# A change to a kernel

A Trainium2 kernel in raw Bass. Each change is traced through the code before it is run; then its result is given, and at the end why.

## The inputs

From the reference program:

~~~python
D_MODEL = 1024
BATCH = 1
SEQ = 256
DEPTH = 2
DEC_BATCH = 1
DEC_SEQ = 64
PAST_LEN = 512
CHUNK = 64
POOL_WINDOWS = (2, 4, 8, 16)
N_POOL_GROUPS = len(POOL_WINDOWS)
POOL_GW = D_MODEL // N_POOL_GROUPS
POOL_BUF = max(POOL_WINDOWS) - 1
WINDOW = 128
N_BACK = WINDOW // CHUNK
HEAD_DIM = 64
N_HEADS = D_MODEL // HEAD_DIM
N_KV_HEADS = 4
GROUP = N_HEADS // N_KV_HEADS
D_FF = 7 * D_MODEL // 2
N_EXPERTS = 8
TOP_K = 2
PLE_DIM = 256
EPS = 1e-6
N_A = DEPTH // 2
N_B = DEPTH - N_A
N_DENSE = (DEPTH + 1) // 2
N_MOE = DEPTH // 2
NEG = -1e30
kernel_name = 'yoco_pool_swa_sink_stream_step'
_drawn_inputs = setup_inputs
def setup_inputs(seed: int = 0) -> dict:
    key = jax.random.key(seed)
    ks = iter(jax.random.split(key, 40))
    f32 = jnp.float32
    def nrm(shape, scale=1.0):
        return jax.random.normal(next(ks), shape, f32) * scale
    kv_buf = _kv_buf_len()
    kvw = N_KV_HEADS * HEAD_DIM
    qw = N_HEADS * HEAD_DIM
    return {
        'x_prompt': nrm((BATCH, SEQ, D_MODEL)),
        'x_sample': nrm((DEC_BATCH, DEC_SEQ, D_MODEL)),
        'state_pool': nrm((N_A, DEC_BATCH, POOL_BUF, D_MODEL)),
        'cache_k': nrm((DEC_BATCH, kv_buf, N_KV_HEADS, HEAD_DIM)),
        'cache_v': nrm((DEC_BATCH, kv_buf, N_KV_HEADS, HEAD_DIM)),
        'p_prompt': nrm((DEPTH, BATCH, SEQ, PLE_DIM)),
        'p_sample': nrm((DEPTH, DEC_BATCH, DEC_SEQ, PLE_DIM)),
        'g_mix': 1.0 + nrm((DEPTH, D_MODEL), 0.05),
        'g_ffn': 1.0 + nrm((DEPTH, D_MODEL), 0.05),
        'g_ple': 1.0 + nrm((DEPTH, D_MODEL), 0.05),
        'g_kv': 1.0 + nrm((D_MODEL,), 0.05),
        'g_final': 1.0 + nrm((D_MODEL,), 0.05),
        'w_pool': nrm((N_A, N_POOL_GROUPS, POOL_GW, POOL_GW), POOL_GW ** -0.5),
        'pool_scale': 1.0 + nrm((N_A, D_MODEL), 0.1),
        'w_q': nrm((N_B, D_MODEL, qw), D_MODEL ** -0.5),
        'b_q': nrm((N_B, qw), 0.02),
        'w_k': nrm((D_MODEL, kvw), D_MODEL ** -0.5),
        'b_k': nrm((kvw,), 0.02),
        'w_v': nrm((D_MODEL, kvw), D_MODEL ** -0.5),
        'b_v': nrm((kvw,), 0.02),
        'w_o': nrm((N_B, qw, D_MODEL), qw ** -0.5),
        'sinks': nrm((N_B, N_HEADS), 0.5),
        'w1_dense': nrm((N_DENSE, D_MODEL, D_FF), D_MODEL ** -0.5),
        'w3_dense': nrm((N_DENSE, D_MODEL, D_FF), D_MODEL ** -0.5),
        'w2_dense': nrm((N_DENSE, D_FF, D_MODEL), D_FF ** -0.5),
        'w_router': nrm((N_MOE, D_MODEL, N_EXPERTS), D_MODEL ** -0.5),
        'b_router': nrm((N_MOE, N_EXPERTS), 0.01),
        'w1_moe': nrm((N_MOE, N_EXPERTS, D_MODEL, D_FF), D_MODEL ** -0.5),
        'w3_moe': nrm((N_MOE, N_EXPERTS, D_MODEL, D_FF), D_MODEL ** -0.5),
        'w2_moe': nrm((N_MOE, N_EXPERTS, D_FF, D_MODEL), D_FF ** -0.5),
        'w_ple_proj': nrm((DEPTH, PLE_DIM, D_MODEL), PLE_DIM ** -0.5),
        'w_ple_gate': nrm((DEPTH, D_MODEL, D_MODEL), D_MODEL ** -0.5),
    }
def setup_inputs(seed=0):
    import zlib
    import numpy as np
    out = dict(_drawn_inputs(seed))
    spreads = {}
    factors = {'g_ple': 2.957, 'b_q': 8.0, 'b_k': 3.053, 'sinks': 34.518, 'b_router': 4.858, 'b_v': 2.674}
    for name, (base, spread) in spreads.items():
        noise = np.random.default_rng([zlib.crc32(name.encode()), seed]).standard_normal(out[name].shape)
        drawn = base * np.exp(spread * noise) if base else spread * noise
        out[name] = __import__('jax').numpy.asarray(drawn.astype(out[name].dtype))
    for name, factor in factors.items():
        out[name] = (out[name] * factor).astype(out[name].dtype)
    return out
~~~

## The kernel

This version passes the check below. Parts that the changes do not touch are left out, as marked.

~~~python
import concourse.bass as bass
from concourse import mybir
from contextlib import ExitStack
F32 = mybir.dt.float32
F32R = mybir.dt.float32r
BF16 = mybir.dt.bfloat16
I32 = mybir.dt.int32
U32 = mybir.dt.uint32
ALU = mybir.AluOpType
ACT = mybir.ActivationFunctionType
AX = mybir.AxisListType
P = 128
D, TP, TS = 1024, 256, 64
T = TP + TS
KC = D // P
FF = 3584
FC = FF // P
NE = 8
# ... lines 19 to 26 left out
UNIT, NRAW, NSPL = 2048, 6, 3
# ... lines 28 to 38 left out
NBK = 7
SEQ = [("g", 0), ("u", 0)]
for _b in range(1, NBK):
    SEQ += [("g", _b), ("u", _b), ("d", _b - 1)]
SEQ += [("d", NBK - 1)]
NU = 2 * len(SEQ)
POS = {s: 2 * n for n, s in enumerate(SEQ)}
QBANK = (4, 6, 4, 6)
# ... lines 47 to 53 stand in the diff
NBACK = NU - 20
assert NU % NRAW == 0 and NU % NSPL == 0 and NRAW % NSPL == 0
RND = NU // NRAW
def build(nc, A):
    ctx = ExitStack()
    with ctx:
        def sb(name, shape, dt=F32):
            return ctx.enter_context(nc.sbuf_tensor("s_" + name, shape, dt))
        def sem(name):
            return ctx.enter_context(nc.semaphore(name))
        PS = ctx.enter_context(nc.psum_tensor("PS", [P, 8, 512], F32))
        raw = sb("raw", [P, NRAW, UNIT])
        Sh, Sl = sb("Sh", [P, NSPL, UNIT], F32R), sb("Sl", [P, NSPL, UNIT], F32R)
# ... lines 67 to 70 left out
        hT = sb("hT", [P, KC, T])
# ... lines 72 to 74 left out
        std = sb("std", [P, T])
        rstd = sb("rstd", [P, T])
        spare = sb("spare", [P, 16])
        eps = sb("eps", [P, 1])
        ones = sb("ones", [P, P])
        ident = sb("ident", [P, P])
        tri = sb("tri", [P, P])
# ... lines 82 to 88 stand in the diff
        trib = sb("trib", [P, P], BF16)
        valid = sb("valid", [P, 3, NE])
        sinks = sb("sinks", [P, 40])
        st = sb("st", [P, 50])
        lg = sb("lg", [P, 3, NE])
        top = sb("top", [P, 3, NE])
        topi = sb("topi", [P, 3, NE], U32)
        rt = sb("rt", [P, 3, 4])
# ... lines 97 to 106 left out
        sn, gs = sb("sn", [P, 2]), sb("gs", [P, 1])
        ix, ixn, ixs = sb("ix", [P, 1], U32), sb("ixn", [P, 1], U32), sb("ixs", [P, 1], U32)
# ... lines 109 to 122 left out
        tail, head = view(G, 7 * D + 8 * BAND, 4 * TS, 4), view(G, 7 * D + 8 * BAND + 4 * TS, 16)
# ... lines 124 to 132 left out
        def squared(k):
            return sq3 if k < 5 else hT
        NKEY = TP + 128 + TS
# ... lines 136 to 151 left out
        x_loaded = [sem("x_loaded0"), sem("x_loaded1")]
        rows_loaded = [sem(f"rows_loaded{t}") for t in range(3)]
        g_loaded, ssq_ready, std3_ready, hrows_ready = sem("g_loaded"), sem("ssq_ready"), sem("std3_ready"), sem("hrows_ready")
        built, inv_ready, head_ready, bands, band_done = sem("built"), sem("inv_ready"), sem("head_ready"), sem("bands"), sem("band_done")
        vec_loaded, small_loaded, hist_loaded, p_loaded, cache_loaded = (sem(n) for n in (
            "vec_loaded", "small_loaded", "hist_loaded", "p_loaded", "cache_loaded"))
        raw_loaded = [sem(f"raw_loaded{s}") for s in range(NRAW)]
        pool_stored, kv_stored, y_stored = sem("pool_stored"), sem("kv_stored"), sem("y_stored")
        hi_ready, lo_ready, unit_done = sem("hi_ready"), sem("lo_ready"), sem("unit_done")
        slots_freed = sem("slots_freed")
        half_done, part_done, kv_left = sem("half_done"), sem("part_done"), sem("kv_left")
        consts, chain = sem("consts"), sem("chain")
        sq_ready, stat_done, std_ready, x_ready = sem("sq_ready"), sem("stat_done"), sem("std_ready"), sem("x_ready")
        sum_ready, sgr_ready, gm_ready, gsc_ready, kvs_ready, qs_ready = (sem(n) for n in ("sum_ready", "sgr_ready", "gm_ready", "gsc_ready", "kvs_ready", "qs_ready"))
        h_ready, hh_ready, hl_ready = sem("h_ready"), sem("hh_ready"), sem("hl_ready")
        ph_ready, pl_ready = sem("ph_ready"), sem("pl_ready")
        silu_done, gu_ready, gh_ready, gl_ready = sem("silu_done"), sem("gu_ready"), sem("gh_ready"), sem("gl_ready")
        eple_ready, sig_ready = sem("eple_ready"), sem("sig_ready")
        k_ready, vT_ready, vt_done, v_ready, q_ready = (sem(n) for n in ("k_ready", "vT_ready", "vt_done", "v_ready", "q_ready"))
# ... lines 171 to 176 stand in the diff
        ixs_ready, ixn_ready, empty_ready = sem("ixs_ready"), sem("ixn_ready"), sem("empty_ready")
        rows_stored, xrow_loaded, ix_ready, sn_ready, fetch_begun = sem("rows_stored"), sem("xrow_loaded"), sem("ix_ready"), sem("sn_ready"), sem("fetch_begun")
        msilu_done, gum_ready, t_done, th_ready, tl_ready = (sem(n) for n in ("msilu_done", "gum_ready", "t_done", "th_ready", "tl_ready"))
        P_ready, gath_done, xh_ready, xl_ready, slots_done, gs_ready = (sem(n) for n in (
            "P_ready", "gath_done", "xh_ready", "xl_ready", "slots_done", "gs_ready"))
        y_ready, y_summed, y_back, yT_done, y_added, stepped = (sem(n) for n in (
            "y_ready", "y_summed", "y_back", "yT_done", "y_added", "stepped"))
        number_ready, number_done, number_taken = sem("number_ready"), sem("number_done"), sem("number_taken")
        rs_ready, yfirst_ready, ysecond_ready = sem("rs_ready"), sem("yfirst_ready"), sem("ysecond_ready")
        PT_ready, yh_ready, yl_ready, scat_done, gate_ready, gpart_ready = (sem(n) for n in (
# ... lines 187 to 189 left out
        def _(sp):
# ... lines 191 to 200 left out
            def expert(e, n, r=0):
                load(Q_MOE + n, A["w_moe"][bass.ds(e * NU + n, 1)].rearrange("a p n -> p (a n)"), r)
            for t in range(3):
                r = TS if t == 2 else P
# ... lines 205 to 215 left out
            sp.dma_start(br[:, :], A["br"]).then_inc(small_loaded, 16)
            sp.dma_start(sinks[:, :], A["sinks"]).then_inc(small_loaded, 16)
            sp.dma_start(wr[:, :, :], A["w_router"].rearrange("(k p) n -> p k n", p=P)).then_inc(small_loaded, 16)
# ... lines 219 to 243 left out
            for t in range(3):
                r = TS if t == 2 else P
# ... lines 246 to 250 left out
            with sp.Fori(0, m * NE + (NE - 1)) as i:
                for n in range(NRAW, NU):
                    expert(i % NE, n, i * RND)
                for n in range(NRAW):
                    load(Q_MOE + NU + n, A["w_moe"][bass.ds(((i + 1) % NE) * NU + n, 1)].rearrange("a p n -> p (a n)"), i * RND)
            last = m * (NE * RND) + (NE - 1) * RND
            for n in range(NRAW, NU):
                expert(NE - 1, n, last)
                if n == NBACK - 4:
                    sp.wait_ge(y_summed, m * (16 * NE) + (64 + 16 * (NE - 1)))
                    for t in range(3):
                        r = TS if t == 2 else P
                        sp.dma_start(yback[0:r, t, :], y_dram[P * t:P * t + r, :]).then_inc(y_back, 16)
            for n in range(4):
                load(Q_MOE + NU + n, A["w_trunk"][Q_MOE + n], last)
            for t in range(3):
                r = TS if t == 2 else P
# ... lines 268 to 275 left out
        def _(pool):
            pool.memset(ones[:, :], 1.0).then_inc(consts, 1)
            pool.memset(eps[:, :], EPS).then_inc(consts, 1)
            pool.iota(iota_i[:, :], pattern=[[1, 16]], base=1, channel_multiplier=0).then_inc(consts, 1)
            pool.dma_start(hrows[TS:TS + HIST, 2, :], A["hist"]).then_inc(hist_loaded, 16)
# ... lines 281 to 285 left out
            pool.wait_ge(consts, 3)
            pool.affine_select(out=ident[:, :], in_=ones[:, :], compare_op=ALU.is_equal, fill=0.0, base=0,
                               pattern=[[-1, P]], channel_multiplier=1).then_inc(consts, 1)
# ... lines 289 to 300 left out
            pool.iota(iota[:, :], pattern=[[1, T]], base=0, channel_multiplier=0,
                      allow_small_or_imprecise_dtypes=True).then_inc(consts, 1)
            pool.iota(slot[:, :], pattern=[[0, 1]], base=0, channel_multiplier=1,
                      allow_small_or_imprecise_dtypes=True).then_inc(consts, 1)
            pool.iota(tg[:, :, 0], pattern=[[0, 3]], base=0, channel_multiplier=1,
                      allow_small_or_imprecise_dtypes=True).then_inc(consts, 1)
            pool.iota(tg[:, :, 1], pattern=[[P, 3]], base=-T, channel_multiplier=0,
                      allow_small_or_imprecise_dtypes=True).then_inc(consts, 1)
            pool.wait_ge(consts, 4)
            pool.affine_select(out=tri[:, :], in_=ones[:, :], compare_op=ALU.is_gt, fill=0.0, base=0,
                               pattern=[[1, P]], channel_multiplier=-1).then_inc(consts, 1)
            pool.memset(valid[:, :, :], 1.0).then_inc(consts, 1)
            pool.memset(onesb[:, :], 1.0).then_inc(consts, 1)
            pool.wait_ge(consts, 11)
            pool.tensor_copy(trib[:, :], tri[:, :]).then_inc(consts, 1)
            pool.wait_ge(consts, 12)
            pool.memset(valid[TS:P, 2, :], 0.0).then_inc(consts, 1)
            pool.wait_ge(consts, 13)
            pool.memset(lg[:, :, :], 0.0).then_inc(consts, 1)
            pool.wait_ge(hrows_ready, 3)
            pool.dma_start(A["pool_prompt"], hrows[P - HIST:P, 1, :]).then_inc(pool_stored, 16)
            pool.dma_start(A["pool_sample"], hrows[TS - HIST:TS, 2, :]).then_inc(pool_stored, 16)
            pool.wait_ge(unit_done, Q_PROJ + 1)
            pool.memset(xrow, 0.0).then_inc(consts, 1)
            pool.wait_ge(consts, NCONST + 2)
# ... lines 326 to 329 left out
            def gather_rows(count):
                pool.wait_ge(ix_ready, count)
                pool.sem_inc(fetch_begun, 1)
                pool.indirect_dma_start(xrow, None, rows_dram, bass.IndirectOffsetOnAxis(ix[:, 0:1], 0)).then_inc(xrow_loaded, 16)
# ... lines 334 to 346 left out
            with pool.Fori(0, m * NE + (NE - 1)) as i:
# ... lines 348 to 352 left out
                pool.indirect_dma_start(y_dram, bass.IndirectOffsetOnAxis(ixs[:, 0:1], 0), yrow, None,
                                        compute_op=ALU.add).then_inc(y_summed, 16)
        @block.scalar
        def _(act):
# ... lines 357 to 360 left out
            def hi(q, r=0):
# ... lines 362 to 364 left out
                for o in (0, UNIT // 2):
                    nc.scalar.activation(Sh[:, q % NSPL, o:o + UNIT // 2], raw[:, q % NRAW, o:o + UNIT // 2], ACT.Copy).then_inc(hi_ready, 1)
            tables = [0]
            def table(f):
                tables[0] += 1
                nc.scalar.activation(spare[:, tables[0]:tables[0] + 1], eps[:, :], f)
# ... lines 371 to 374 left out
            def root(k):
                act.wait_ge(stat_done, k + 1)
                nc.scalar.activation(std[:, :], PS[:, STATB[k], 0:T], ACT.Sqrt, bias=eps[:, :], scale=1.0 / D).then_inc(std_ready, 1)
            def root_columns(k):
                act.wait_ge(stat_done, k + 1)
                nc.scalar.activation(stdc[:, 0:2], PS[:, STATB[k], 0:2], ACT.Sqrt, bias=eps[:, :], scale=1.0 / D)
                nc.scalar.activation(stdc[0:TS, 2:3], PS[0:TS, STATB[k], 2:3], ACT.Sqrt, bias=eps[0:TS, :], scale=1.0 / D).then_inc(std_ready, 1)
            def weighted(g, k, c0, c1):
                out = hT if k == 4 else xw
                for c in range(c0, c1):
                    act.wait_ge(x_ready, KC * (k - 1) + c + 1)
                    nc.scalar.activation(out[:, c, :], xT[:, c, :], ACT.Copy, scale=vec[:, g, c:c + 1]).then_inc(h_ready, 1)
            def high_g(s, g, k, c0=0, c1=KC):
                for c in range(c0, c1):
                    act.wait_ge(x_ready, KC * (k - 1) + (c | (k == 1)) + 1)
                    nc.scalar.activation(operand(Ah, s, c), xT[:, c, :], ACT.Copy, scale=vec[:, g, c:c + 1]).then_inc(hh_ready, 1)
            act.wait_ge(consts, 2)
# ... lines 392 to 399 left out
            for c in range(KC):
                act.wait_ge(band_done, c + 1)
                nc.scalar.activation(Ah3[:, c, :], PS[:, c, 0:T], ACT.Copy).then_inc(hh_ready, 1)
# ... lines 403 to 413 left out
            def high_gu(d, src):
                o = GUOFF[d]
                nc.scalar.activation(view(Ah, o, 2 * T), src, ACT.Copy).then_inc(gh_ready, 1)
# ... lines 417 to 444 left out
            nc.scalar.activation(view(Ah, PA[0], 2 * T), pT[:, :], ACT.Copy).then_inc(ph_ready, 1)
            def embedding(layer, q, n):
# ... lines 447 to 451 left out
                nc.scalar.activation(ep3s[layer][:, c, :], PS[:, EBANK[n] if layer else c, 0:T], ACT.Copy).then_inc(eple_ready, 1)
            def gate_phase(layer, k, s, g, q, r, ahead):
# ... lines 454 to 460 left out
                table(ACT.Sqrt)
# ... lines 462 to 475 left out
                if layer:
# ... lines 477 to 479 left out
                    table(ACT.Sqrt)
                    root_columns(k + 1)
                    act.wait_ge(rs_ready, 2)
                    for t in range(3):
                        r = TS if t == 2 else P
                        act.wait_ge(hrow_done, 7 + t)
                        nc.scalar.activation(yrows[0:r, t, 0:512], PS[0:r, t, :], ACT.Copy, scale=rsc[0:r, t:t + 1]).then_inc(yfirst_ready, 1)
# ... lines 487 to 490 left out
            table(ACT.Sqrt)
# ... lines 492 to 503 left out
            for a in range(2):
                nc.scalar.activation(kTt[:, a, 0:TP], hT[:, a, 0:TP], ACT.Identity, bias=vec[:, B_K, a:a + 1])
                nc.scalar.activation(kTt[:, a, TP + 128:NKEY], hT[:, a, TP:T], ACT.Identity,
                                     bias=vec[:, B_K, a:a + 1]).then_inc(k_ready, 1)
            act.wait_ge(kvs_ready, 2)
            for a in range(2):
                nc.scalar.activation(vT[:, a, :], hT[:, 2 + a, :], ACT.Identity, bias=vec[:, B_V, a:a + 1]).then_inc(vT_ready, 1)
            hi(Q_V + 3)
            act.wait_ge(p_loaded, 32)
            nc.scalar.activation(view(Ah, PA[1], 2 * T), pT[:, :], ACT.Copy).then_inc(ph_ready, 1)
            def query(u):
                act.wait_ge(qs_ready, u + 1)
                for c in (2 * u, 2 * u + 1):
                    nc.scalar.activation(qT[:, c, :], hT[:, 4 + 2 * (u % 2) + c % 2, :], ACT.Identity, bias=vec[:, B_Q, c:c + 1]).then_inc(q_ready, 1)
                if u < 3:
                    hi(Q_Q + u + 3)
            def exps(j):
# ... lines 521 to 525 left out
                for h in range(2):
                    nc.scalar.activation(pp[:, b0 + h, 0:256], PS[:, b0 + h, 0:256], ACT.Exp, scale=0.125,
                                         bias=neg[:, h:h + 1], accum_out=acc[:, h:h + 1])
                    nc.scalar.activation(pp[:, b0 + h, 256:384], PS[:, b0 + h, 256:384], ACT.Exp, scale=0.125,
                                         bias=neg[:, 2 + h:3 + h], accum_out=acc[:, 2 + h:3 + h])
                nc.scalar.activation(psm[:, j % 2, 0:192].rearrange("p (b n) -> p b n", b=2), PS[:, b0:b0 + 2, 384:480], ACT.Exp,
                                     scale=0.125, bias=neg[:, 4:5], accum_out=acc[:, 4:5])
                nc.scalar.activation(st[:, o + 20:o + 25], st[:, o + 10:o + 15], ACT.Exp).then_inc(exp_done, 1)
            def high_o(j):
                act.wait_ge(pv_done, j + 1)
                nc.scalar.activation(Ah3[:, j, :], PS[:, PVBANK[j % 2], 0:T], ACT.Copy).then_inc(oh_ready, 1)
            table(ACT.Exp)
# ... lines 538 to 543 left out
            for j in range(KC):
                if 1 <= j < KC - 1:
                    exps(j + 1)
                for n in range(2):
                    act.wait_ge(pT_done, 2 * j + n + 1)
                    nc.scalar.activation(pTr[:, 2 * (j % 2) + n, :], PS[:, 5 + n, :], ACT.Copy).then_inc(pT_ready, 1)
                if j:
                    high_o(j - 1)
            high_o(KC - 1)
            hi(Q_O + 2)
            table(ACT.Sqrt)
            hi(Q_O + 3)
            for u in range(4):
                for c in (2 * u, 2 * u + 1):
                    squares(4, c, c + 1)
# ... lines 559 to 566 stand in the diff
                r = TS if t == 2 else P
# ... lines 568 to 576 stand in the diff
                nc.scalar.activation(view(Ah, 512 * hf, 512), PS[:, 1 + 3 * hf, :], ACT.Copy).then_inc(xh_ready, 1)
            hi(Q_O + 6)
            for n in range(KC):
                embedding(1, Q_EMB, n)
            high_x(0, 1)
            high_x(1, 2)
            hi(Q_O + 7)
            act.wait_ge(routed, 1)
            m = act.value_load(extra[0:1, 0:1], min_val=0, max_val=2)
            def turn(at, last):
                def high_t(b):
                    act.wait_ge(t_done, at(NBK) + (b + 1))
                    nc.scalar.activation(view(Ah, 1024 + 512 * (b % 2), 512), PS[:, 0, :], ACT.Copy).then_inc(th_ready, 1)
                for n in range(NU):
                    kind, b = SEQ[n // 2]
                    if n % 2 and kind == "g":
                        act.wait_ge(unit_done, at(NU) + (Q_MOE + n + 1))
# ... lines 594 to 596 left out
                    if n == NU - 4:
# ... lines 598 to 601 left out
                    if n == NU - 1:
                        act.wait_ge(unit_done, at(NU) + (Q_MOE + NU))
# ... lines 604 to 606 left out
                        for hf in range(2):
                            if last:
                                nc.scalar.activation(view(ysh, 512 * hf, 512), PS[:, 6 + hf, :], ACT.Copy, scale=gs[:, 0:1]).then_inc(yh_ready, 1)
                            else:
                                nc.scalar.activation(yrow[:, 512 * hf:512 * hf + 512], PS[:, 6 + hf, :], ACT.Copy,
# ... lines 612 to 617 left out
            gate_phase(1, 5, 5, G_PLE1, Q_MOE + NU - 1, end, False)
        @block.tensor
        def _(pe):
            def mm(out, w, m, start, stop, **kw):
                return nc.tensor.matmul(out, w, m, start=start, stop=stop, **kw)
            def mm3(out, wh, wl, xh, xl, start, stop, **kw):
                mm(out, wh, xh, start, False, **kw)
                mm(out, wh, xl, False, False, **kw)
                return mm(out, wl, xh, False, stop, **kw)
# ... lines 627 to 635 left out
            def norm(k):
                pe.wait_ge(sum_ready, k)
                mm(PS[:, STATB[k], 0:T], ones[:, :], squared(k)[:, 0, :], True, True).then_inc(stat_done, 1)
            def norm_columns(k):
                pe.wait_ge(sum_ready, k)
                for t in range(3):
                    r = TS if t == 2 else P
                    last = mm(PS[0:r, STATB[k], t:t + 1], squared(k)[:, 0, P * t:P * t + r], ones[:, 0:1], True, True)
                last.then_inc(stat_done, 1)
            def banded(t, c):
                g, r = c // 2, TS + HIST if t == 2 else P
                o, n, w = ((0, BAND, first), (P, P, steady), (TP, TS, tail))[t]
                return mm(PS[:, c, o:o + n], hrows[0:r, t, P * c:P * c + P], w[0:r, g, 0:n], t == 0, t == 2, skip_group_check=True)
# ... lines 649 to 673 left out
            pe.wait_ge(consts, NCONST)
# ... lines 675 to 761 left out
            def gate_phase(layer, k, s, q, r):
# ... lines 763 to 776 left out
                if layer:
                    def turned(t, c, bank):
                        r = TS if t == 2 else P
                        return nc.tensor.transpose(PS[0:r, bank, P * (c % 4):P * (c % 4) + P], xw[:, c, P * t:P * t + r], ident[:, :])
                    pe.wait_ge(h_ready, KC + 4)
# ... lines 782 to 785 left out
                    pe.wait_ge(h_ready, KC + 7)
# ... lines 787 to 790 left out
                    norm_columns(k + 1)
                    pe.wait_ge(h_ready, KC + 8)
# ... lines 793 to 799 left out
            def scores(j):
                a, b0 = j // 4, 2 * (j % 2)
                def part(b, half, c0, cols, q0, keys):
                    o = 64 * b
                    return mm(PS[64 * half:64 * half + 64, b0 + b, c0:c0 + cols], qT[o:o + 64, j, q0:q0 + 64],
                              kTt[o:o + 64, a, keys:keys + cols], True, True, skip_group_check=True)
                def sample(b, half):
                    o = 64 * b
                    return mm(PS[o:o + 64, b0 + half, 384:480], qT[o:o + 64, j, TP:T],
                              kTt[o:o + 64, a, TP + 96 * half:TP + 96 * half + 96], True, True, skip_group_check=True)
# ... lines 810 to 823 left out
            for u in range(4):
# ... lines 825 to 838 left out
                if u == 1:
                    pe.wait_ge(vT_ready, 2)
                    for t in range(3):
                        n = TS if t == 2 else P
                        for a in range(2):
                            o = 256 * (t % 2) + P * a
                            last = nc.tensor.transpose(PS[0:n, t // 2, o:o + P], vT[:, a, P * t:P * t + n], ident[:, :])
                    last.then_inc(vt_done, 1)
            def transposed(j):
                for n in range(2):
# ... lines 849 to 853 left out
                    for blk in range(4):
                        src = psm[:, j % 2, P * n:P * n + P] if blk == 3 else pp[:, 2 * (j % 2) + n, P * blk:P * blk + P]
                        last = nc.tensor.transpose(PS[:, 5 + n, P * blk:P * blk + P], src, ident[:, :])
                    last.then_inc(pT_done, 1)
            def outputs(j):
# ... lines 859 to 862 left out
                for step in range(5):
                    for b in range(2):
                        o, h, bank = 64 * b, 2 * (j % 2) + b, PVBANK[j % 2]
                        vc = slice(64 * (2 * a + b), 64 * (2 * a + b) + 64)
                        if step < 2:
                            mm(PS[o:o + 64, bank, P:2 * P], vv[:, step, vc], pTr[:, h, P * step:P * step + P], step == 0, step == 1, skip_group_check=True)
                        elif step == 2:
                            mm(PS[o:o + 64, bank, 0:P], vv[:, 0, vc], pTr[:, h, 2 * P:3 * P], True, True, skip_group_check=True)
                        elif step == 3:
                            mm(PS[o:o + 64, bank, TP:T], vv[:, 3, vc], pTr[:, 2 * (j % 2), 384 + o:384 + o + 64], True, False, skip_group_check=True)
                        else:
                            last = mm(PS[o:o + 64, bank, TP:T], vv[0:64, 2, vc], pTr[0:64, 2 * (j % 2) + 1, 384 + o:384 + o + 64], False, True, skip_group_check=True)
# ... lines 875 to 880 left out
                transposed(j)
                if j:
                    outputs(j - 1)
            outputs(KC - 1)
            def rows(half):
                for t in range(3):
                    r = TS if t == 2 else P
# ... lines 888 to 915 stand in the diff
                for i in range(min(t, 2) + 1):
                    w = trib if i == t else onesb
                    last = mm(PS[:, 1, 8 * t:8 * t + 8], w[:, :], sel[:, i, :], i == 0, i == min(t, 2))
            last.then_inc(pos_done, 1)
            def gather(count):
                pe.wait_ge(xrow_loaded, count * 16)
                for hf in range(2):
                    for c in range(4):
                        last = nc.tensor.transpose(PS[:, 1 + 3 * hf, P * c:P * c + P], xrow[:, 512 * hf + P * c:512 * hf + P * c + P], ident[:, :])
                    last.then_inc(gath_done, 1)
            def slot_info():
                for t in range(3):
                    last = mm(PS[:, 1, 0:5], Pm[:, t, :], tg[:, t, :], t == 0, t == 2)
# ... lines 929 to 931 left out
            for t in range(3):
                last = mm(PS[:, 1, 0:2], Pm[:, t, :], tg[:, t, 0:2], t == 0, t == 2)
            last.then_inc(number_done, 1)
# ... lines 935 to 943 left out
            def turn(at, last):
# ... lines 945 to 956 left out
                def transposes(b):
                    pe.wait_ge(gum_ready, at(NBK) + (b + 2))
                    pe.wait_ge(tl_ready, at(NBK) + (b + 1))
                    for q in range(4):
                        done = nc.tensor.transpose(PS[:, 0, P * q:P * q + P], gum[:, b % 2, P * q:P * q + P], ident[:, :])
                    done.then_inc(t_done, 1)
                def down(b, h):
# ... lines 964 to 968 left out
                    for f in range(2):
                        if POS["d", b] + h == NU - 4 and f == 1:
# ... lines 971 to 976 left out
                def earlier(c):
# ... lines 978 to 981 left out
                    for t in range(3):
                        r = TS if t == 2 else P
                        done = nc.tensor.transpose(PS[:, 1, P * t:P * t + r], yback[0:r, t, P * c:P * c + P], ident[0:r, 0:r])
                    done.then_inc(yT_done, 1)
                for kind, b in SEQ:
                    if kind == "u" and b:
                        transposes(b - 1)
                    if POS[kind, b] == NU - 4 and not last:
# ... lines 990 to 1008 left out
            for c in range(KC):
# ... lines 1010 to 1012 left out
                mm(PS[:, c, 0:T], ysh[:, o], PT[:, :], True, False)
                mm(PS[:, c, 0:T], ysl[:, o], PT[:, :], False, True).then_inc(scat_done, 1)
            gate_phase(1, 5, 5, Q_MOE + NU - 1, end)
        @block.vector
        def _(v):
# ... lines 1018 to 1022 left out
            def lo(q, r=0):
                for half in range(2):
                    v.wait_ge(hi_ready, r * (2 * NRAW) + (2 * q + half + 1))
                    o = half * (UNIT // 2)
                    last = nc.vector.tensor_tensor(Sl[:, q % NSPL, o:o + UNIT // 2], raw[:, q % NRAW, o:o + UNIT // 2],
                                                   Sh[:, q % NSPL, o:o + UNIT // 2].bitcast(F32), ALU.subtract)
# ... lines 1029 to 1031 left out
            def norm(k):
                v.wait_ge(std_ready, k + 1)
                link(nc.vector.reciprocal(rstd[:, :], std[:, :]))
# ... lines 1035 to 1038 left out
            def tree(k):
                v.wait_ge(sq_ready, KC * k + KC)
                q3 = squared(k)
                for n in (4, 2):
                    link(nc.vector.tensor_tensor(q3[:, 0:n, :], q3[:, 0:n, :], q3[:, n:2 * n, :], ALU.add))
                nc.vector.tensor_tensor(q3[:, 0, :], q3[:, 0, :], q3[:, 1, :], ALU.add).then_inc(sum_ready, 1)
            def added(k, c):
                v.wait_ge(sq_ready, KC * k + c + 1)
                ins = nc.vector.tensor_tensor(squared(k)[:, 0, :], squared(k)[:, 0, :], squared(k)[:, c, :], ALU.add)
# ... lines 1048 to 1054 left out
            v.wait_ge(consts, 3)
# ... lines 1056 to 1058 left out
            link(nc.vector.tensor_tensor(head, head, ident[:, 0:16], ALU.subtract))
            def band(g, w):
# ... lines 1061 to 1063 left out
                nc.vector.tensor_copy(tail[0:TS, g, :], steady[0:TS, g, 0:TS])
                nc.vector.tensor_copy(tail[TS:TS + HIST, g, :], steady[TS:TS + HIST, g, BAND - TS:BAND]).then_inc(bands, 1)
            def normed(t):
                r = TS if t == 2 else P
# ... lines 1068 to 1085 left out
            for c in range(KC):
# ... lines 1087 to 1094 left out
                else:
                    v.wait_ge(unit_done, Q_POOL + 1)
                nc.vector.scalar_tensor_tensor(out=xT[:, c, :], in0=PS[:, c, 0:T], scalar=vec[:, POOL_SC, c:c + 1],
                                               in1=xT[:, c, :], op0=ALU.mult, op1=ALU.add).then_inc(x_ready, 1)
                if c > 4:
                    low_g(1, G_FFN0, c - 1)
            low_g(1, G_FFN0, KC - 1)
# ... lines 1102 to 1107 stand in the diff
                v.wait_ge(silu_done, r * 6 + (2 * b + 4))
                nc.vector.tensor_tensor(sg, sg, rstd2, ALU.mult).then_inc(sgr_ready, 1)
                v.wait_ge(sgr_ready, r * 3 + (b + 1))
                v.wait_ge(unit_done, r * 6 + (Q_UP + 2 * b + 2))
                nc.vector.tensor_tensor(out, sg, PS[:, bank:bank + 2, 0:T], ALU.mult).then_inc(gu_ready, 2)
            def gate_scaled(r, b):
                bank = 4 if isinstance(r, int) and r == 0 and b == 1 else 0
# ... lines 1115 to 1151 left out
            for c in range(KC):
# ... lines 1153 to 1156 left out
                nc.vector.tensor_tensor(xT[:, c, :], xT[:, c, :], PS[:, (c + 4) % 8, 0:T], ALU.add).then_inc(x_ready, 1)
# ... lines 1158 to 1160 left out
            def gate_phase(layer, k, s, g, q, r, ahead):
# ... lines 1162 to 1167 left out
                for c in range(KC + 1):
# ... lines 1169 to 1174 left out
                    if c:
# ... lines 1176 to 1179 left out
                        nc.vector.tensor_tensor(xT[:, d, :], xT[:, d, :], gtm[:, d % 2, :], ALU.add).then_inc(x_ready, 1)
# ... lines 1181 to 1196 left out
            for a in range(2):
                nc.vector.tensor_tensor(hT[:, 2 * a:2 * a + 2, :], PS[:, 2 * a:2 * a + 2, 0:T], rstd2, ALU.mult).then_inc(kvs_ready, 1)
# ... lines 1199 to 1202 left out
            def query_scaled(u):
# ... lines 1204 to 1206 left out
                nc.vector.tensor_tensor(hT[:, 4 + 2 * (u % 2):6 + 2 * (u % 2), :], PS[:, QBANK[u]:QBANK[u] + 2, 0:T], rstd2,
# ... lines 1208 to 1215 left out
            nc.vector.tensor_copy(vv[0:TS, 2, :], PS[0:TS, 1, 0:256]).then_inc(v_ready, 1)
# ... lines 1217 to 1226 left out
            v.wait_ge(small_loaded, 48)
            def maxima(j):
# ... lines 1229 to 1231 left out
                nc.vector.reduce_max(mx[:, 0:2], PS[:, b0:b0 + 2, 0:256], AX.X)
                nc.vector.reduce_max(mx[:, 2:4], PS[:, b0:b0 + 2, 256:384], AX.X)
                link(nc.vector.reduce_max(mx[:, 4:5], PS[:, b0:b0 + 2, 384:480], AX.XY))
# ... lines 1235 to 1237 left out
            def probabilities(j):
# ... lines 1239 to 1241 left out
                link(nc.vector.tensor_tensor(acc, acc, es, ALU.add))
# ... lines 1243 to 1263 left out
            for u in range(4):
                for c in (2 * u, 2 * u + 1):
# ... lines 1266 to 1269 left out
                    nc.vector.tensor_tensor(xT[:, c, :], xT[:, c, :], PS[:, c % 4, 0:T], ALU.add).then_inc(x_ready, 1)
                    if c >= 2:
                        added(4, c - 1)
                if u < 2:
                    lo(Q_O + u + 4)
            added(4, KC - 1)
            v.wait_ge(std_ready, 5)
            nc.vector.reciprocal(rsc[:, 0:2], stdc[:, 0:2])
            link(nc.vector.reciprocal(rsc[0:TS, 2:3], stdc[0:TS, 2:3]))
            v.sem_inc(rs_ready, 1)
            v.wait_ge(consts, NCONST + 2)
# ... lines 1281 to 1287 stand in the diff
                last = nc.vector.max(top[:, t, :], lg[:, t, :])
            link(last)
            for t in range(3):
                last = nc.vector.max_index(topi[:, t, :], top[:, t, :], lg[:, t, :])
            link(last)
            nc.vector.tensor_tensor(rt[:, :, 0], top[:, :, 1], top[:, :, 0], ALU.subtract).then_inc(top_ready, 1)
            link(nc.vector.tensor_copy(rt[:, :, 2:4], topi[:, :, 0:2]))
            numbers = iota[:, None, 0:NE].broadcast_to([P, 3, NE])
            def column(c):
                return rt[:, :, c:c + 1].broadcast_to([P, 3, NE])
            nc.vector.tensor_tensor(gate[:, :, :], numbers, column(2), ALU.is_equal)
            link(nc.vector.tensor_tensor(oh[:, :, :], numbers, column(3), ALU.is_equal))
            link(nc.vector.tensor_tensor(eq[:, :, :], gate[:, :, :], oh[:, :, :], ALU.add))
            nc.vector.tensor_tensor(sel[:, :, :], eq[:, :, :], valid[:, :, :], ALU.mult).then_inc(sel_ready, 1)
            v.wait_ge(pos_done, 1)
            link(nc.vector.scalar_tensor_tensor(out=posm[:, :, :], in0=PS[:, 1, 0:24].rearrange("p (t e) -> p t e", t=3), scalar=1.0,
                                                in1=sel[:, :, :], op0=ALU.add, op1=ALU.mult))
            nc.vector.tensor_scalar(posm[:, :, :], posm[:, :, :], -1.0, None, ALU.add).then_inc(stepped, 1)
            link(nc.vector.reduce_max(cnt[0:1, 0:1], PS[0:1, 1, 24:32], AX.X))
            def one_hots(e, steps):
# ... lines 1308 to 1312 left out
                nc.vector.tensor_scalar(posm[:, :, bass.ds(e, 1)], posm[:, :, bass.ds(e, 1)], float(-P), None, ALU.add).then_inc(stepped, 1)
# ... lines 1314 to 1316 left out
            def take_slots(count):
                v.wait_ge(slots_done, count)
                nc.vector.reduce_sum(sn[:, 0:1], PS[:, 1, 0:2], AX.X)
                nc.vector.reduce_sum(sn[:, 1:2], PS[:, 1, 2:5], AX.X).then_inc(sn_ready, 1)
                v.wait_ge(sn_ready, count)
                nc.vector.tensor_scalar(ix[:, :], sn[:, 0:1], float(T), float(T - 1), ALU.add, ALU.min).then_inc(ix_ready, 1)
            def place_slots(count):
                nc.vector.scalar_tensor_tensor(out=empty[:, :], in0=sn[:, 0:1], scalar=0.0, in1=slot[:, :],
                                               op0=ALU.is_ge, op1=ALU.mult).then_inc(empty_ready, 1)
                v.wait_ge(empty_ready, count)
                nc.vector.scalar_tensor_tensor(out=ixn[:, :], in0=sn[:, 0:1], scalar=float(T), in1=empty[:, :],
                                               op0=ALU.add, op1=ALU.add).then_inc(ixn_ready, 1)
            def use_gates(count):
                nc.vector.tensor_copy(gs[:, :], sn[:, 1:2]).then_inc(gs_ready, 1)
            v.wait_ge(stepped, 1)
# ... lines 1332 to 1337 stand in the diff
            link(nc.vector.tensor_tensor(rt[:, :, 1], rt[:, :, 1], rt[:, :, 0], ALU.mult))
# ... lines 1339 to 1348 stand in the diff
            nc.vector.tensor_copy(extra[0:1, 0:1], cnt[0:1, 3:4]).then_inc(routed, 1)
            v.wait_ge(gpart_ready, 4)
            nc.vector.tensor_copy(tg[:, :, 2:5], gpart[:, :, 0:1, :]).then_inc(P_ready, 1)
            v.wait_ge(P_ready, 1)
            nc.vector.tensor_scalar(posm[:, :, 0:1], posm[:, :, 0:1], float(-P), None, ALU.add).then_inc(stepped, 1)
            v.wait_ge(slots_done, 1)
            nc.vector.reduce_sum(sn[:, 1:2], PS[:, 1, 2:5], AX.X).then_inc(sn_ready, 1)
            v.wait_ge(sn_ready, 1)
# ... lines 1357 to 1364 left out
            def turn(at, last, following=None):
# ... lines 1366 to 1369 left out
                for n in range(NU):
                    kind, b = SEQ[n // 2]
                    if n % 2 and kind == "u":
                        v.wait_ge(msilu_done, at(NBK) + (b + 1))
                        v.wait_ge(unit_done, at(NU) + (Q_MOE + n + 1))
# ... lines 1375 to 1377 left out
                    if last:
                        if n == 0:
                            nc.vector.tensor_scalar(PT[:, :], iota[:, :], -float(T), sn[:, 0:1], ALU.add, ALU.is_equal).then_inc(PT_ready, 1)
                        if n % 2 == 0 and 0 <= n - NBACK < 2 * KC:
                            c = (n - NBACK) // 2
                            v.wait_ge(yT_done, c + 1)
                            nc.vector.tensor_tensor(xT[:, c, :], xT[:, c, :], PS[:, 1, 0:T], ALU.add).then_inc(y_added, 1)
                    else:
                        if n == NU // 2:
# ... lines 1387 to 1395 left out
                    if n == NU - 4:
# ... lines 1397 to 1400 left out
                    if n == NU - 1:
# ... lines 1402 to 1410 left out
                    if not last or n < NU - 1:
# ... lines 1412 to 1415 left out
            for c in range(KC):
                v.wait_ge(scat_done, c + 1)
                nc.vector.tensor_tensor(xT[:, c, :], xT[:, c, :], PS[:, c, 0:T], ALU.add).then_inc(x_ready, 1)
# ... lines 1419 to 1421 left out
            lo(Q_MOE + NU - 1 + NSPL, m * (NE * RND) + (NE - 1) * RND)
            gate_phase(1, 5, 5, G_PLE1, Q_MOE + NU - 1, m * (NE * RND) + (NE - 1) * RND, False)
# ... lines 1424 to 1426 left out
            nc.vector.reciprocal(rsc[:, 0:2], stdc[:, 0:2])
            link(nc.vector.reciprocal(rsc[0:TS, 2:3], stdc[0:TS, 2:3]))
            v.sem_inc(rs_ready, 1)
            for t in range(3):
                r = TS if t == 2 else P
                v.wait_ge(hrow_done, 10 + t)
                nc.vector.tensor_scalar(yrows[0:r, t, 512:D], PS[0:r, 3 + t, :], rsc[0:r, t:t + 1], None, ALU.mult).then_inc(ysecond_ready, 1)
def kernel(**inputs):
    import numpy as np
    import concourse.bacc as bacc
    from concourse.bass_utils import run_bass_kernel_spmd as run
    a = {k: np.asarray(x) for k, x in inputs.items()}
    def chunks(x):
        return x.reshape(KC, P).T
    heads = [(2 * aa + b) * 4 + r for aa in range(2) for r in range(4) for b in range(2)]
    bq = a["b_q"][0].reshape(16, 64)[heads].reshape(KC, P).T
    bk = np.zeros((P, KC), a["b_k"].dtype)
    bk[:, 0:2] = a["b_k"].reshape(2, P).T
    bv = np.zeros((P, KC), a["b_v"].dtype)
    bv[:, 0:2] = a["b_v"].reshape(2, P).T
# ... lines 1447 to 1449 left out
    sink = np.zeros((P, 40), sk.dtype)
# ... lines 1451 to 1454 left out
    def rows(w, n):
        return w.reshape(n, -1, P, w.shape[1]).transpose(0, 2, 1, 3).reshape(n, P, UNIT)
    def columns(w, u):
        return rows(w[:, 256 * u:256 * u + 256], 1)
    wq = a["w_q"][0].reshape(D, 16, 64)[:, heads].reshape(D, D)
    wo = a["w_o"][0].reshape(16, 64, D)[heads].reshape(D, D)
    moe = np.empty((NE, NU, P, UNIT), a["w1_moe"].dtype)
    for n in range(NU):
        kind, b = SEQ[n // 2]
        h = n % 2
        if kind == "d":
            o = 512 * b + 256 * h
            moe[:, n] = rows(a["w2_moe"][0][:, o:o + 256].reshape(NE * 256, D), NE)
        else:
            w = a["w1_moe" if kind == "g" else "w3_moe"][0][:, 512 * h:512 * h + 512, 512 * b:512 * b + 512]
            moe[:, n] = rows(w.reshape(NE * 512, 512), NE)
    ins = {
        "x_rows": np.concatenate([a["x_prompt"][0], a["x_sample"][0]], 0),
        "g_rows": np.broadcast_to(a["g_mix"][0], (P, D)),
        "xT": np.concatenate([a["x_prompt"][0], a["x_sample"][0]], 0).T.reshape(KC, P, T).transpose(1, 0, 2).reshape(P, KC * T),
        "pT": np.concatenate([a["p_prompt"][:, 0], a["p_sample"][:, 0]], 1).transpose(0, 2, 1),
        "hist": a["state_pool"][0, 0],
        "vec": np.stack(vecs, 1),
        "br": np.broadcast_to(a["b_router"][0], (P, NE)),
        "sinks": sink,
        "cache_kT": a["cache_k"][0].transpose(1, 2, 0).reshape(256, 128),
        "cache_v": a["cache_v"][0].reshape(128, 256),
        "w_trunk": np.concatenate(
            [rows(a["w_pool"][0].reshape(D, 256), 1)]
            + [columns(a[w][0], u) for u in range(NUP) for w in ("w1_dense", "w3_dense")]
# ... lines 1485 to 1491 stand in the diff
    nc = bacc.Bacc("TRN2", target_bir_lowering=False, num_devices=1)
    A, arrays = {}, {}
    for name, x in ins.items():
        arrays["in_" + name] = np.ascontiguousarray(x)
        A[name] = nc.dram_tensor("in_" + name, x.shape, mybir.dt.from_np(x.dtype), kind="ExternalInput").ap()
    for name, shape in outs.items():
        A[name] = nc.dram_tensor("out_" + name, shape, F32, kind="ExternalOutput").ap()
    build(nc, A)
    r = run(nc, [arrays], core_ids=[0]).results[0]
    o = {name: np.asarray(r["out_" + name]) for name in outs}
    y = o["y"]
    def keys(x):
        return np.ascontiguousarray(x.reshape(4, 64, 128).transpose(2, 0, 1))[None]
    return (np.ascontiguousarray(y[:TP])[None], np.ascontiguousarray(y[TP:])[None],
            o["pool_prompt"][None, None], o["pool_sample"][None, None],
            keys(o["kT_prompt"]), o["v_prompt"].reshape(1, 128, 4, 64), keys(o["kT_sample"]), o["v_sample"].reshape(1, 128, 4, 64))
~~~

## The check

Each version is built for the chip and then run in the instruction-level simulator with its race detector on. The run must end, and the outputs must be finite and agree with the reference within bounds. A version can fail by a data race, a semaphore race, a deadlock, NaN or inf, wrong values, a read of memory that it has not written, or a refusal by the build. The simulator fills memory that was never written with NaN and refuses most reads of bytes that still belong to an earlier tile.

## Change 1, to the kernel above

~~~diff
--- before.py
+++ after.py
@@ -47,7 +47,7 @@
 PVBANK = (7, 4)
 ORDS = ((4, 5, 6, 7, 0, 1, 2, 3), (0, 1, 2, 3, 4, 5, 6, 7))
 EBANK = (4, 0, 5, 2, 6, 3, 4, 0)
-LBANK = (7, 1, 7)
+LGROUP = 32
 STATB = {1: 7, 2: 7, 3: 7, 4: 1, 5: 7, 6: 7}
 assert POS["d", 0] == KC
 NSLOT = NU // 2 + 3
@@ -82,7 +82,8 @@
         iota_i = sb("iota_i", [P, 16], I32)
         inv = sb("inv", [P, 16])
         iota = sb("iota", [P, T])
-        wr = sb("wr", [P, KC, NE])
+        wr = sb("wr", [P, KC, LGROUP])
+        fold = sb("fold", [P, NE])
         br = sb("br", [P, NE])
         stdc, rsc = sb("stdc", [P, 3]), sb("rsc", [P, 3])
         onesb = sb("onesb", [P, P], BF16)
@@ -171,6 +172,7 @@
         masked, crossed = sem("masked"), sem("crossed")
         score_done, max_ready, exp_done, p_ready = sem("score_done"), sem("max_ready"), sem("exp_done"), sem("p_ready")
         pT_done, pT_ready, pv_done, oh_ready, ol_ready = sem("pT_done"), sem("pT_ready"), sem("pv_done"), sem("oh_ready"), sem("ol_ready")
+        fold_ready, part_logits, part_moved = sem("fold_ready"), sem("part_logits"), sem("part_moved")
         lg_done, top_ready, gexp_ready, sel_ready, pos_done, routed = (sem(n) for n in (
             "lg_done", "top_ready", "gexp_ready", "sel_ready", "pos_done", "routed"))
         hrow_done, hrow_ready = sem("hrow_done"), sem("hrow_ready")
@@ -559,8 +561,9 @@
                     weighted(G_FFN1, 4, c, c + 1)
                 if u < 2:
                     hi(Q_O + u + 4)
+            act.wait_ge(part_logits, 1)
+            nc.scalar.activation(std[:, :], PS[:, 7, 0:T], ACT.Copy).then_inc(part_moved, 1)
             root_columns(4)
-            table(ACT.Exp)
             act.wait_ge(rs_ready, 1)
             for n in range(6):
                 t, half = n // 2, n % 2
@@ -568,9 +571,9 @@
                 act.wait_ge(hrow_done, 4 + t if half else t + 1)
                 nc.scalar.activation(hrow[0:r, t, 512 * half:512 * half + 512], PS[0:r, EBANK[n], :], ACT.Copy,
                                      scale=rsc[0:r, t:t + 1]).then_inc(hrow_ready, 1)
-                if n == 3:
-                    act.wait_ge(top_ready, 1)
-                    nc.scalar.activation(rt[:, :, 1], rt[:, :, 0], ACT.Exp).then_inc(gexp_ready, 1)
+            table(ACT.Exp)
+            act.wait_ge(top_ready, 1)
+            nc.scalar.activation(rt[:, :, 1], rt[:, :, 0], ACT.Exp).then_inc(gexp_ready, 1)
             table(ACT.Silu)
             def high_x(hf, count):
                 act.wait_ge(gath_done, count)
@@ -888,28 +891,31 @@
                     for q in range(4):
                         last = nc.tensor.transpose(PS[0:r, EBANK[2 * t + half], P * q:P * q + P], hT[:, 4 * half + q, P * t:P * t + r], ident[:, :])
                     last.then_inc(hrow_done, 1)
-            def logits(k0, k1, blocks):
-                for k in range(k0, k1):
-                    for t in blocks:
-                        r = TS if t == 2 else P
-                        last = mm(PS[0:r, LBANK[t], 8 + NE * t:8 + NE * t + NE], hT[:, k, P * t:P * t + r], wr[:, k, :], k == 0, k == KC - 1,
-                                  skip_group_check=True)
-                return last
+            def logits(k):
+                o = LGROUP * (k % 4)
+                return mm(PS[o:o + LGROUP, 7, 0:T], wr[:, k, :], hT[:, k, :], k < 4, k >= 4, skip_group_check=True)
+            def folded():
+                for t in range(3):
+                    r = TS if t == 2 else P
+                    last = mm(PS[0:r, 7, NE * t:NE * t + NE], std[:, P * t:P * t + r], fold[:, :], True, True)
+                last.then_inc(lg_done, 1)
             for u in range(4):
                 wh, wl = unit(Q_O + u, KC)
                 if u >= 2:
                     pe.wait_ge(x_ready, 3 * KC + 2 * u - 2)
                 for f in range(2):
                     dense(PS[:, 2 * (u % 2) + f, 0:T], wh, wl, f, Ah3, Al3, (ol_ready, 0)).then_inc(unit_done if f else half_done, 1)
-            pe.wait_ge(h_ready, 4)
+            pe.wait_ge(small_loaded, 48)
+            pe.wait_ge(h_ready, KC - 1)
+            for k in range(KC - 1):
+                logits(k)
+            pe.wait_ge(h_ready, KC)
+            logits(KC - 1).then_inc(part_logits, 1)
+            norm_columns(4)
+            pe.wait_ge(fold_ready, 1)
+            pe.wait_ge(part_moved, 1)
+            folded()
             rows(0)
-            pe.wait_ge(small_loaded, 48)
-            pe.wait_ge(h_ready, 6)
-            logits(0, 6, (0, 1))
-            pe.wait_ge(h_ready, KC)
-            logits(6, KC, (0, 1))
-            norm_columns(4)
-            logits(0, KC, (2,)).then_inc(lg_done, 1)
             rows(1)
             pe.wait_ge(sel_ready, 1)
             for t in range(4):
@@ -1102,6 +1108,8 @@
             tree(1)
             lo(3)
             norm(1)
+            v.wait_ge(consts, 4)
+            nc.vector.reduce_sum(fold[:, :], ident[:, :].rearrange("p (g e) -> p e g", g=4)[:, 0:NE, :], AX.X).then_inc(fold_ready, 1)
             v.wait_ge(pool_stored, 32)
             def glu_dense(r, b, out):
                 bank = 6 if isinstance(r, int) and r == 0 and b == 1 else 2
@@ -1281,7 +1289,7 @@
             v.wait_ge(lg_done, 1)
             for t in range(3):
                 r = TS if t == 2 else P
-                last = nc.vector.scalar_tensor_tensor(out=lg[0:r, t, :], in0=PS[0:r, LBANK[t], 8 + NE * t:8 + NE * t + NE], scalar=rsc[0:r, t:t + 1],
+                last = nc.vector.scalar_tensor_tensor(out=lg[0:r, t, :], in0=PS[0:r, 7, NE * t:NE * t + NE], scalar=rsc[0:r, t:t + 1],
                                                       in1=br[0:r, :], op0=ALU.mult, op1=ALU.add)
             link(last)
             for t in range(3):
@@ -1332,6 +1340,10 @@
             for t in range(3):
                 last = nc.vector.tensor_scalar(Pm[:, t, :], iota[:, 0:P], posm[:, t, 0:1], None, ALU.is_equal)
             last.then_inc(number_ready, 1)
+            v.wait_ge(number_done, 1)
+            nc.vector.reduce_sum(sn[:, 0:1], PS[:, 1, 0:2], AX.X).then_inc(number_taken, 1)
+            v.wait_ge(number_taken, 1)
+            nc.vector.tensor_scalar(ix[:, :], sn[:, 0:1], float(T), float(T - 1), ALU.add, ALU.min).then_inc(ix_ready, 1)
             v.wait_ge(gexp_ready, 1)
             link(nc.vector.tensor_scalar(rt[:, :, 0], rt[:, :, 1], 1.0, None, ALU.add))
             link(nc.vector.reciprocal(rt[:, :, 0], rt[:, :, 0]))
@@ -1339,10 +1351,6 @@
             nc.vector.tensor_tensor(gate[:, :, :], gate[:, :, :], column(0), ALU.mult)
             link(nc.vector.tensor_tensor(oh[:, :, :], oh[:, :, :], column(1), ALU.mult))
             nc.vector.tensor_tensor(gate[:, :, :], gate[:, :, :], oh[:, :, :], ALU.add).then_inc(gate_ready, 1)
-            v.wait_ge(number_done, 1)
-            nc.vector.reduce_sum(sn[:, 0:1], PS[:, 1, 0:2], AX.X).then_inc(number_taken, 1)
-            v.wait_ge(number_taken, 1)
-            nc.vector.tensor_scalar(ix[:, :], sn[:, 0:1], float(T), float(T - 1), ALU.add, ALU.min).then_inc(ix_ready, 1)
             nc.vector.tensor_scalar(cnt[0:1, 1:2], cnt[0:1, 0:1], float(P), None, ALU.is_gt)
             link(nc.vector.tensor_scalar(cnt[0:1, 2:3], cnt[0:1, 0:1], float(2 * P), None, ALU.is_gt))
             link(nc.vector.tensor_tensor(cnt[0:1, 3:4], cnt[0:1, 1:2], cnt[0:1, 2:3], ALU.add))
@@ -1485,7 +1493,7 @@
             + [rows(a["w2_dense"][0], NUP), rows(a["w_ple_proj"][0], 1)] + [columns(a["w_ple_gate"][0], u) for u in range(4)]
             + [rows(a["w_k"], 1), rows(a["w_v"], 1)] + [columns(wq, u) for u in range(4)] + [columns(wo, u) for u in range(4)]
             + [rows(a["w_ple_proj"][1], 1)] + [columns(a["w_ple_gate"][1], u) for u in range(4)], 0),
-        "w_moe": moe.reshape(NE * NU, P, UNIT), "w_router": a["w_router"][0],
+        "w_moe": moe.reshape(NE * NU, P, UNIT), "w_router": np.pad(a["w_router"][0], ((0, 0), (0, LGROUP - NE))),
     }
     outs = {"y": (T, D), "pool_prompt": (HIST, D), "pool_sample": (HIST, D), "kT_prompt": (256, 128), "kT_sample": (256, 128),
             "v_prompt": (128, 256), "v_sample": (128, 256)}
~~~

### Trace

1. The hunks, in order.
 - Constants: `LBANK` goes and `LGROUP = 32` comes.
 - Buffers: `wr` becomes [128, 8, 32]; `fold` [128, 8] is new.
 - Semaphores: `fold_ready`, `part_logits`, `part_moved` are new.
 - Scalar: a copy of PSUM bank 7 into `std` before `root_columns(4)`; the `table(ACT.Exp)` and the gate `Exp` move after the six `hrow` copies.
 - Tensor: `logits(k)` writes [32, 320] into bank 7 at partition 32*(k%4); `folded()` writes [r, 8] into bank 7; `rows(0)` moves after both.
 - Vector: a `reduce_sum` of `ident` into `fold`; the `lg` reads move to bank 7, column 8t; the `sn`/`ix` block moves before the `gexp_ready` wait.
 - Host: `w_router` is padded to 32 columns.

2. Load of `wr`. The source is [1024, 32], rearranged "(k p) n -> p k n" to [128, 8, 32], which equals the destination. `np.pad` writes zeros in columns 8..31, so none of `wr` is unwritten. The loads of `br`, `sinks` and `wr` bring `small_loaded` to 48, and `pe.wait_ge(small_loaded, 48)` stands before the first `logits`. Growth is 8*24*4 = 768 bytes plus 32 for `fold` per partition; the total cannot be formed from the printed lines.

3. The value of `fold`. `ident[:, :].rearrange("p (g e) -> p e g", g=4)[:, 0:NE, :]` has e = 0..31 cut to 0..7 and g = 0..3. Reducing g gives 1 where p % 32 == e, else 0. Who wrote `ident`? Pool's increments are `ones`, `eps`, `iota_i` (3), then `ident` (4), after `pool.wait_ge(consts, 3)`. Could a later iota supply the fourth increment? By this point Vector has passed `norm(1)`, which depends on tensor work issued after `pe.wait_ge(consts, NCONST)`, so the constants are already complete. The output is fp32 and distinct from the input.

4. Matmul legality. `logits(k)` has stationary `wr[:, k, :]` [128, 32], moving `hT[:, k, :]` [128, 320], and output [32, 320] at partitions 0, 32, 64 or 96. Both inputs are fp32 and start at partition 0. Does partition 96 break a rule? The Trainium skill's TensorE page lists 0/32/64/96 as column tile positions, with the column taken from where the output starts. 32 columns at 96 end at 128. 320 fp32 is 1280 bytes, inside a bank. No `tile_position` is passed; the code's `PS[64 * half:64 * half + 64, ...]` outputs show derivation at 64, but 96 has no printed example, so a small builder risk remains.

5. Accumulation flags. k=0: partitions 0..31, start. k=1, 2, 3: 32, 64, 96, start. k=4: 0..31, no start, stop. k=7: 96..127, stop. Does the start at k=3 clear the bits of k=0? The Trainium skill's PSUM page says a clearing matmul covers the bank times the 32-partition quadrants it writes, and each group fills exactly one quadrant. So k=4 adds to k=0. All use the full row range, so the warning about different row tiles into one bank does not apply.

6. Earlier users of bank 7. `PVBANK` puts even j there, last j=6; `high_o(6)` and the low copy read it. The output projection waits through `(ol_ready, 0)` for its chunks, including 6, before finishing. The chunks of `hT` depend on that projection, and the first `logits` waits `h_ready` 7. `QBANK[1]` = 6 also used bank 7, for queries consumed before the scores. No outstanding reader of bank 7 appears.

7. `hT` and its counts. `weighted(G_FFN1, 4, c, c + 1)` increments `h_ready` once per chunk: 7 admits chunks 0..6 and 8 admits chunk 7. The removed wait of 4 guarded `rows(0)`; `rows(0)` now follows the wait of 8. Its banks 4, 5, 6 and those of `rows(1)`, 0, 2, 3, have prior readers already finished: chunk 7's `x_ready` follows Vector's earlier reads of banks 4, 5, 6 and its in-order adds from banks 0..3, Scalar's own copies from these banks come before the `weighted` that brings `h_ready` to 8, and the wait of 8 covers both.

8. Reuse of `std`. Its earlier reader is `reciprocal(rstd, std)`, linked, for the query norm and before. Could the Scalar copy overtake it? Scalar waits `part_logits` 1; that needs `hT` chunk 7, which needs Vector adds issued long after that linked reciprocal. The write is ordered. All 128 partitions and 320 columns are written, and all of bank 7's 0:320 was written by the four groups, so no unwritten bytes reach the fold. Later `root` writes to `std` need statistics from PE instructions that follow `folded()` on the in-order matmul stream.

9. Bank 7's second use. `folded()` waits `part_moved` 1, set by the Scalar copy itself, so PE does not overwrite while Scalar reads. t=0: `std[:, 0:128]` by `fold` gives [128, 8] at columns 0..7; t=1: columns 8..15; t=2: `std[:, 256:320]`, 64 rows, columns 16..23. Each starts and stops on its own, and a later start clears bits, not data. Per token and expert the sum adds the four groups' partitions e, 32+e, 64+e, 96+e: the whole dot product. The zero columns add 0.

10. Is there a cycle? PE: `logits`, `norm_columns(4)` (waits `sum_ready` 4), `fold_ready`, `part_moved`, `folded`. Vector reaches `sum_ready` 4 through `added(4, KC - 1)`, which needs only the squares; Scalar issues those in its u loop before `act.wait_ge(part_logits, 1)`. Scalar then copies, waits `stat_done` 5, and raises `std_ready` and later the hrows. Vector waits `std_ready` 5, raises `rs_ready`, then waits `lg_done`. PE needs nothing more of Scalar after `part_moved` for `folded()` and the two `rows`. The chain ends.

11. Bank neighbours. `norm_columns(4)` writes bank 1 while Scalar may read bank 7: different banks. The position matmuls rewrite bank 1 only after `sel_ready`, which follows `rsc` and hence Scalar's reads. Vector reads bank 7 after `lg_done` while `rows` writes 4, 5, 6, 0, 2, 3. Vector reads exactly rows 0:r.

12. The late `Exp`. Scalar finishes all six copies; these need `hrow_done` 1, 4, 2, 5, 3, 6, raised by `rows(0)` then `rows(1)` without waiting for selection. Then it waits `top_ready` 1, reads `rt[:, :, 0]` and writes `rt[:, :, 1]`. Vector's overwrite of `rt[:, :, 0]` still follows `v.wait_ge(gexp_ready, 1)`. The linked write to `rt[:, :, 2:4]` touches other columns.

13. The moved `ix` block. `number_ready` precedes it. Could `number_done` need `gate_ready`, now raised later? Lines 929 to 931, just before those matmuls, are left out. Their operands `Pm` and `tg[:, t, 0:2]` come from Vector's one-hots and Pool's iotas, not from `gate`; the gate parts enter `tg` 2:5 later, behind `gpart_ready`. If Pool orders its gate work before its row gather, Vector still reaches `gate_ready` after `gexp_ready`, which needs no gather. The `sn` and `ix` chain keeps its own waits, and `gs`-related `sn[:, 1:2]` still comes later.

14. Weighing. The riskiest new access is the second use of bank 7 and of `std`: `pe.wait_ge(part_moved, 1)` and the quadrant-wise clearing close it. Remaining doubt lies in the builder's treatment of the output at partition 96, the unformed space total and the hidden line before `number_done`. No printed line fails, so the forecast is a pass.

Verdict before the run: it passes the check (chance of passing: 77 in 100).

### Result

The version passed the check. It also gave the right result on a Trainium2 chip.

## Why change 1 passed

A near version failed with a data race:

~~~text
PsumBankConflict: PSUM bank conflict (core 0): Activation READ(PS) and the earlier PE WRITE(PS) both use PSUM bank 1, partitions 0-31, and nothing orders them: the earlier instruction is PE instruction #3070 and engine Activation is only synchronized with PE instructions through #3068.
Prior Instruction I-5346 :  PE Matmult out=[dt.float32@PS_set+528:[[4096, 128], [1, 8]]] in=[dt.float32@s_fold_set:[[8, 128], [1, 8]], dt.float32@s_std_set+128:[[320, 128], [1, 128]]] start_tensor_calc=True stop_tensor_calc=True tile_size=(128, 128) tile_position=(0, 0) 
[cut]
~~~

From that version to this one:

~~~diff
--- before.py
+++ after.py
@@ -898,5 +898,5 @@
                 for t in range(3):
                     r = TS if t == 2 else P
-                    last = mm(PS[0:r, 1, 8 + NE * t:8 + NE * t + NE], std[:, P * t:P * t + r], fold[:, :], True, True)
+                    last = mm(PS[0:r, 7, NE * t:NE * t + NE], std[:, P * t:P * t + r], fold[:, :], True, True)
                 last.then_inc(lg_done, 1)
             for u in range(4):
@@ -1290,5 +1290,5 @@
             for t in range(3):
                 r = TS if t == 2 else P
-                last = nc.vector.scalar_tensor_tensor(out=lg[0:r, t, :], in0=PS[0:r, 1, 8 + NE * t:8 + NE * t + NE], scalar=rsc[0:r, t:t + 1],
+                last = nc.vector.scalar_tensor_tensor(out=lg[0:r, t, :], in0=PS[0:r, 7, NE * t:NE * t + NE], scalar=rsc[0:r, t:t + 1],
                                                       in1=br[0:r, :], op0=ALU.mult, op1=ALU.add)
             link(last)
~~~

The change could most easily have broken at the bank that `folded()` writes. `norm_columns(4)` writes bank 1 (`STATB` has 4: 1) and signals `stat_done`. Scalar's `root_columns(4)` then reads bank 1 after `act.wait_ge(stat_done, k + 1)`. That wait covers PE only up to the last norm matmul, and `folded()` follows at once on PE, held only by `fold_ready` and `part_moved`. `part_moved` comes from the copy that Scalar issues before `root_columns(4)`, so it does not cover the root's read.

The near version put the fold in `PS[0:r, 1, 8 + NE * t:...]`. Its message names a PE Matmult with `s_fold_set` and `s_std_set+128` as inputs, writing `PS_set+528`, which is bank 1, column 16 (t=1), against a Scalar read of bank 1, with Scalar synchronized only through #3068. The cut message does not print the reading instruction; it is likely one of the two `Sqrt` reads. The columns differ, but the Trainium skill's PSUM page says two engines in one bank and quadrant collide whatever the address.

In the passing version the fold writes `PS[0:r, 7, NE * t:NE * t + NE]`. Scalar's only nearby read of bank 7 is the copy into `std`, and `pe.wait_ge(part_moved, 1)` orders it before the fold.

The trace in hindsight. The forecast was right. Steps 9 and 11 decided it: `part_moved` orders the copy's read of bank 7 before the fold. Step 11 put the norm's bank 1 against the copy's bank 7, but did not pair the fold's write with the root's read of bank 1, the pair that the near version broke.

Step 6's "`QBANK[1]` = 6 also used bank 7, for queries consumed before the scores" is neither shown nor refuted by the printed lines: the order of queries and scores is in left-out code. Steps 6, 8 and 13 lean on left-out lines.

The simulator pass and the right chip result settle step 4's doubt over partition 96, the space total and the lines before `number_done`.

To carry over. When a matmul is added straight after one whose PSUM result another engine reads, compare banks and quadrants rather than columns, and check that a wait orders the new write after that read or that it goes to another bank.
